# A change to a kernel

A Trainium2 kernel in Tile. Each change is traced through the code before it is run; then its result is given, and at the end why.

## The inputs

From the reference program:

~~~python
D_MODEL = 1024
BATCH = 1
SEQ = 512
DEPTH = 1
N_HEADS = 8
HEAD_DIM = 64
V_DIM = 2 * HEAD_DIM
QK_WIDTH = N_HEADS * 2 * HEAD_DIM
ATTN_WIDTH = N_HEADS * V_DIM
LRU_WIDTH = D_MODEL
LRU_BLOCKS = 8
LRU_BLOCK = LRU_WIDTH // LRU_BLOCKS
CONV_WIDTH = 4
LRU_C = 8.0
D_FF = 4 * D_MODEL
N_BUCKETS = 32
MAX_DISTANCE = 128
Q_BLOCK = 128
EPS = 1e-6
IN_WIDTH = 3 * QK_WIDTH // 2 * 0 + QK_WIDTH + QK_WIDTH + ATTN_WIDTH + 2 * LRU_WIDTH + 2 * D_MODEL
kernel_name = 'hybrid_diffattn_rglru_gated_block'
_drawn_inputs = setup_inputs
def setup_inputs(seed: int = 0) -> dict:
    key = jax.random.key(seed)
    ks = jax.random.split(key, 24)
    f32 = jnp.float32
    nrm = lambda k, shape, scale: jax.random.normal(k, shape, f32) * scale
    gain = lambda k, shape: 1.0 + 0.05 * jax.random.normal(k, shape, f32)
    x = jax.random.normal(ks[0], (BATCH, SEQ, D_MODEL), f32)
    u = jax.random.uniform(ks[15], (DEPTH, LRU_WIDTH), f32, minval=0.9, maxval=0.999)
    a0 = u ** (1.0 / LRU_C)
    lru_lambda = jnp.log(a0) - jnp.log1p(-a0)
    return {
        'x': x,
        'norm_mix_g': gain(ks[1], (DEPTH, D_MODEL)),
        'w_in': nrm(ks[2], (DEPTH, D_MODEL, IN_WIDTH), D_MODEL ** -0.5),
        'q_norm_g': gain(ks[3], (DEPTH, HEAD_DIM)),
        'k_norm_g': gain(ks[4], (DEPTH, HEAD_DIM)),
        'lambda_q1': nrm(ks[5], (DEPTH, HEAD_DIM), 0.1),
        'lambda_k1': nrm(ks[6], (DEPTH, HEAD_DIM), 0.1),
        'lambda_q2': nrm(ks[7], (DEPTH, HEAD_DIM), 0.1),
        'lambda_k2': nrm(ks[8], (DEPTH, HEAD_DIM), 0.1),
        'subln_g': gain(ks[9], (DEPTH, V_DIM)),
        'conv_w': nrm(ks[10], (DEPTH, CONV_WIDTH, LRU_WIDTH), CONV_WIDTH ** -0.5),
        'conv_b': nrm(ks[11], (DEPTH, LRU_WIDTH), 0.02),
        'w_rg_a': nrm(ks[12], (DEPTH, LRU_BLOCKS, LRU_BLOCK, LRU_BLOCK), LRU_BLOCK ** -0.5),
        'b_rg_a': nrm(ks[13], (DEPTH, LRU_BLOCKS, LRU_BLOCK), 0.02),
        'w_rg_x': nrm(ks[14], (DEPTH, LRU_BLOCKS, LRU_BLOCK, LRU_BLOCK), LRU_BLOCK ** -0.5),
        'b_rg_x': nrm(ks[16], (DEPTH, LRU_BLOCKS, LRU_BLOCK), 0.02),
        'lru_lambda': lru_lambda,
        'w_proj_attn': nrm(ks[17], (DEPTH, ATTN_WIDTH, D_MODEL), ATTN_WIDTH ** -0.5),
        'w_proj_rnn': nrm(ks[18], (DEPTH, LRU_WIDTH, D_MODEL), LRU_WIDTH ** -0.5),
        'w_out': nrm(ks[19], (DEPTH, D_MODEL, D_MODEL), D_MODEL ** -0.5),
        'norm_mlp_g': gain(ks[20], (DEPTH, D_MODEL)),
        'w_up': nrm(ks[21], (DEPTH, D_MODEL, D_FF), D_MODEL ** -0.5),
        'w_down': nrm(ks[22], (DEPTH, D_FF, D_MODEL), D_FF ** -0.5),
        'rel_bias': nrm(ks[23], (N_BUCKETS, N_HEADS), 0.5),
    }
def setup_inputs(seed=0):
    import zlib
    import numpy as np
    out = dict(_drawn_inputs(seed))
    spreads = {}
    factors = {'k_norm_g': 2.701, 'lambda_q1': 64.0, 'lambda_k2': 3.396, 'b_rg_a': 64.0, 'b_rg_x': 39.255}
    for name, (base, spread) in spreads.items():
        noise = np.random.default_rng([zlib.crc32(name.encode()), seed]).standard_normal(out[name].shape)
        drawn = base * np.exp(spread * noise) if base else spread * noise
        out[name] = __import__('jax').numpy.asarray(drawn.astype(out[name].dtype))
    for name, factor in factors.items():
        out[name] = (out[name] * factor).astype(out[name].dtype)
    return out
~~~

## The kernel

This version passes the check below. Lines that stand in the diff are not repeated here, as marked.

~~~python
import math
from contextlib import ExitStack
import numpy as np
import concourse.bass as bass
import concourse.tile as tile
from concourse import mybir
from concourse.masks import make_identity
from concourse._compat import with_exitstack
F32 = mybir.dt.float32
F32R = mybir.dt.float32r
I32 = mybir.dt.int32
AF = mybir.ActivationFunctionType
ALU = mybir.AluOpType
AX = mybir.AxisListType
P = 128
S = 512
DM = 1024
NT = S // P
KT = DM // P
NH = 8
DFF = 4096
EPS = 1e-6
LAMBDA_INIT = 0.8 - 0.6 * math.exp(0.0)
NBUCKET = 32
TW = 640
MASKED = -1e30
C_CW, C_CB, C_BA, C_BX, C_LM, C_QG, C_KG, C_SG = 0, 32, 40, 48, 56, 64, 65, 66
NSM = 67
@with_exitstack
def tile_block(ctx: ExitStack, tc: tile.TileContext, x, w_in, w_rga, w_rgx, w_pa, w_pr, w_o,
               w_up, w_dn, rel_bias, smalls, lamv, g_mix, g_mlp, onehot, out):
    nc = tc.nc
    cp = ctx.enter_context(tc.tile_pool(name="cp", bufs=1))
    dp = ctx.enter_context(tc.tile_pool(name="dp", bufs=1, space=bass.MemoryType.DRAM))
# ... lines 35 to 44 stand in the diff
            raw = wp.tile([P, a, b], F32, tag="wraw", name="wraw")
            nc.sync.dma_start(raw, src)
            hi = wp.tile([P, a, b], F32R, tag="whi", name="whi")
            A.copy(hi, raw)
            lo = wp.tile([P, a, b], F32R, tag="wlo", name="wlo")
            V.tensor_tensor(out=lo, in0=raw, in1=hi.bitcast(F32), op=ALU.subtract)
        return hi, lo
    def wcols(w, k0, c0):
        return wload(w[k0 * P:(k0 + 4) * P, c0:c0 + 256].rearrange("(k p) c -> p k c", p=P), 4, 256)
    def wrows(w, k0, c0):
        return wload(w[k0 * P:(k0 + 2) * P, c0:c0 + 512].rearrange("(k p) c -> p k c", p=P), 2, 512)
    def mm3(o, l, r, first, last):
        T.matmul(o, l[0], r[0], start=first, stop=False)
        T.matmul(o, l[0], r[1], start=False, stop=False)
        T.matmul(o, l[1], r[0], start=False, stop=last)
    def split(hi, lo, src, scale=None):
        if scale is None:
            A.copy(hi, src)
            V.tensor_tensor(out=lo, in0=src, in1=hi.bitcast(F32), op=ALU.subtract)
# ... lines 64 to 71 stand in the diff
                kk = 4 * u + k
                r = acts(kk)
# ... lines 74 to 80 stand in the diff
    G.memset(ones, 1.0)
    mhalf = cp.tile([P, 16], F32, name="mhalf")
    G.memset(mhalf, -0.5)
    def rstd_of(dst, ss, n, width):
        t = sm.tile([P, width], F32, tag="ms", name="ms")
# ... lines 86 to 98 stand in the diff
            d = [z[:, 4 * g:4 * g + 4, t * P:(t + 1) * P] for z in dst]
            split(d[0], d[1], pv)
    smt = cp.tile([P, NSM], F32, name="smt")
    with tc.tile_pool(name="p1", bufs=1) as p1:
        gb = p1.tile([P, DM], F32, name="gb")
        xs = []
        for t in range(NT):
            xt = p1.tile([P, DM], F32, tag="x", name="x", bufs=4)
            nc.sync.dma_start(xt, x[t * P:(t + 1) * P, :])
            xs.append(xt)
            if t == 0:
                G.dma_start(gb, g_mix.broadcast_to([P, DM]))
                G.dma_start(smt, smalls)
        for t in range(NT):
# ... lines 113 to 119 stand in the diff
        ts = slice(t * P, (t + 1) * P)
        return hT[0][:, k, ts], hT[1][:, k, ts]
    qg = cp.tile([P, 1], F32, name="qg")
    V.tensor_scalar(out=qg, in0=smt[:, C_QG:C_QG + 1], scalar1=0.125, scalar2=None, op0=ALU.mult)
    kg = smt[:, C_KG:C_KG + 1]
    sg = cp.tile([P, 1], F32, name="sg")
    V.tensor_scalar(out=sg, in0=smt[:, C_SG:C_SG + 1], scalar1=1.0 - LAMBDA_INIT, scalar2=None, op0=ALU.mult)
    hb = cp.tile([P, 16], F32, name="hb")
    V.tensor_scalar(out=hb, in0=smt[:, C_BA:C_BA + 16], scalar1=0.5, scalar2=None, op0=ALU.mult)
    lneg = cp.tile([P, 1], F32, name="lneg")
    sp = cp.tile([P, 3, KT], F32, name="sp")
    with tc.tile_pool(name="p2", bufs=1) as p2:
        lt = p2.tile([P, 2, 2, 64], F32, name="lt")
        G.dma_start(lt, lamv.rearrange("(o a b c) -> o a b c", o=1, a=2, b=2).broadcast_to([P, 2, 2, 64]))
        pr = p2.tile([P, 2, 64], F32, name="pr")
        V.tensor_tensor(out=pr, in0=lt[:, :, 0, :], in1=lt[:, :, 1, :], op=ALU.mult)
        ls = p2.tile([P, 2], F32, name="ls")
        V.tensor_reduce(out=ls, in_=pr, axis=AX.X, op=ALU.add)
        le = p2.tile([P, 2], F32, name="le")
        A.activation(le, ls, AF.Exp)
        V.scalar_tensor_tensor(out=lneg, in0=le[:, 1:2], scalar=-LAMBDA_INIT, in1=le[:, 0:1], op0=ALU.add, op1=ALU.subtract)
        lam = smt[:, C_LM:C_LM + KT]
        def t8(n):
            return p2.tile([P, KT], F32, name=n, tag=n)
        ab, e, den, s, s2, po, tmp, mx = (t8(n) for n in ("ab", "e", "den", "s", "s2", "po", "tmp", "mx"))
        A.activation(ab, lam, AF.Abs)
        A.activation(e, ab, AF.Exp, scale=-1.0)
        V.tensor_scalar(out=den, in0=e, scalar1=2.0, scalar2=None, op0=ALU.add)
        V.reciprocal(tmp, den)
        V.tensor_tensor(out=s, in0=e, in1=tmp, op=ALU.mult)
        V.tensor_tensor(out=s2, in0=s, in1=s, op=ALU.mult)
        V.memset(po, 1.0 / 17.0)
        for j in range(7, -1, -1):
            V.tensor_tensor(out=tmp, in0=po, in1=s2, op=ALU.mult)
            V.tensor_scalar(out=po, in0=tmp, scalar1=1.0 / (2 * j + 1), scalar2=None, op0=ALU.add)
        V.tensor_tensor(out=tmp, in0=po, in1=s, op=ALU.mult)
        V.tensor_scalar(out=mx, in0=lam, scalar1=-1.0, scalar2=0.0, op0=ALU.mult, op1=ALU.max)
        V.scalar_tensor_tensor(out=den, in0=tmp, scalar=2.0, in1=mx, op0=ALU.mult, op1=ALU.add)
        V.tensor_scalar(out=sp[:, 0, :], in0=den, scalar1=-4.0, scalar2=None, op0=ALU.mult)
        V.tensor_scalar(out=sp[:, 1, :], in0=den, scalar1=2.0, scalar2=None, op0=ALU.mult)
        oh = p2.tile([64, TW], F32, name="oh")
        G.dma_start(oh, onehot)
        rb = p2.tile([64, 32], F32, name="rb")
        G.memset(rb, 0.0)
        G.memset(rb[32:33, :], MASKED)
        G.dma_start(rb[0:NBUCKET, 0:NH], rel_bias)
        tb = p2.tile([32, TW], F32, name="tb")
        for c0, n in ((0, 512), (512, 128)):
            ps = psum("at")
            T.matmul(ps[:32, :n], rb, oh[:, c0:c0 + n], start=True, stop=True)
            V.tensor_copy(tb[:, c0:c0 + n], ps[:32, :n])
        tdram = dp.tile([NH, TW], F32, name="tdram")
        nc.sync.dma_start(tdram, tb[:NH, :])
        trep = dp.tile([NH, P * TW], F32, name="trep")
        nc.sync.dma_start(trep.rearrange("h (r y) -> h r y", r=P), tdram.rearrange("h (o y) -> h o y", o=1).broadcast_to([NH, P, TW]))
    rdram = dp.tile([NH, S], F32, name="rdram")
    es_act = ExitStack()
# ... lines 177 to 291 stand in the diff
            for a, (x0, y0) in enumerate(((0, 0), (0, 1), (1, 0))):
# ... lines 293 to 390 stand in the diff
    h2T = [fin.tile([P, KT, S], F32R, tag=f"h2T{j}", name=f"h2T{j}") for j in range(2)]
    x2, ss2 = [], []
    for t in range(NT):
        xt = fin.tile([P, DM], F32, tag="x2", name="x2", bufs=4)
# ... lines 395 to 404 stand in the diff
            mm3(ps[t], (mT[k][0][:, ts], mT[k][1][:, ts]), (u[0][:, k % 2, :], u[1][:, k % 2, :]), k == 0, k == KT - 1)
        if half == 0:
# ... lines 407 to 439 stand in the diff
                q = fin.tile([P, S], F32, tag="rsq", name="rsq", bufs=2)
                A.activation(q, r, AF.Square)
                f = 2 * j + c
                if f < 8:
                    u = fin.tile([P, 2, S], F32R, tag="up", name="up", bufs=11)
# ... lines 445 to 468 stand in the diff
    nf = np.maximum(n, 1).astype(np.float32)
    large = 16 + (np.log(nf / np.float32(16)) / np.float32(math.log(8.0)) * np.float32(16)).astype(np.int32)
    b = np.where(n < 16, n, np.minimum(large, NBUCKET - 1))
    oh = np.zeros((64, TW), np.float32)
    for y in range(TW):
        oh[b[y] if d[y] >= 0 else NBUCKET, y] = 1.0
    return oh
def kernel(**inputs):
    import concourse.bacc as _bacc
    from concourse.bass_utils import run_bass_kernel_spmd as _run
    g = {k: np.asarray(v) for k, v in inputs.items()}
    pt = lambda a: a.reshape(-1, KT, P).transpose(2, 0, 1).reshape(P, -1)
    smalls = np.concatenate([
        pt(g["conv_w"][0]), pt(g["conv_b"]), pt(g["b_rg_a"].reshape(1, DM)), pt(g["b_rg_x"].reshape(1, DM)), pt(g["lru_lambda"]),
        np.tile(g["q_norm_g"][0], 2).reshape(P, 1), np.tile(g["k_norm_g"][0], 2).reshape(P, 1), g["subln_g"][0].reshape(P, 1)], axis=1)
    lamv = np.concatenate([g["lambda_q1"][0], g["lambda_k1"][0], g["lambda_q2"][0], g["lambda_k2"][0]])
    ins = dict(x=g["x"][0], w_in=g["w_in"][0], w_rga=g["w_rg_a"][0], w_rgx=g["w_rg_x"][0], w_pa=g["w_proj_attn"][0],
               w_pr=g["w_proj_rnn"][0], w_o=g["w_out"][0], w_up=g["w_up"][0], w_dn=g["w_down"][0], rel_bias=g["rel_bias"],
               smalls=smalls, lamv=lamv, g_mix=g["norm_mix_g"], g_mlp=g["norm_mlp_g"], onehot=_onehot())
    nc = _bacc.Bacc("TRN2", target_bir_lowering=False, num_devices=1)
    arrays, args = {}, []
    for name, a in ins.items():
        a = np.ascontiguousarray(a)
        arrays[f"in_{name}_dram"] = a
        args.append(nc.dram_tensor(f"in_{name}_dram", a.shape, mybir.dt.from_np(a.dtype), kind="ExternalInput").ap())
    args.append(nc.dram_tensor("out_0_dram", (S, DM), F32, kind="ExternalOutput").ap())
    with tile.TileContext(nc) as tc:
        tile_block(tc, *args)
    r = _run(nc, [arrays], core_ids=[0])
    return r.results[0]["out_0_dram"].reshape(1, S, DM)
~~~

## The check

Each version is built for the chip and then run in the instruction-level simulator with its race detector on. The run must end, and the outputs must be finite and agree with the reference within bounds. A version can fail by a data race, a semaphore race, a deadlock, NaN or inf, wrong values, a read of memory that it has not written, or a refusal by the build. The simulator fills memory that was never written with NaN and refuses most reads of bytes that still belong to an earlier tile. Tile gives a tile its slot at its first write; tiles of one tag take their slots in the order in which the code first writes them, while other ready work may be reordered; a deadlock over slots is found when the kernel is built. The race detector takes semaphore waits and drains, with what follows from them, as order. Queue order serves between TensorE's matmuls and transposes, except in the row-tile case below; on another engine it does not order a compute instruction's write after an earlier compute instruction's read, whatever the distance. It also counts as data races, when nothing orders them, two engines on one PSUM bank and 32-partition quadrant, reads included; two matmuls from different row tiles of one tiling mode into one bank and quadrant; and two Pool instructions in which different Q7 cores both read or both write the same 16 partitions, the cores being counted from each operand's start partition. A wait on an engine's compute instruction covers its earlier compute instructions. Most reads of SBUF or PSUM bytes last written under another tensor's name are refused, padding included.

## Change 1, to the kernel above

~~~diff
--- before.py
+++ after.py
@@ -35,10 +35,15 @@
     wp = ctx.enter_context(tc.tile_pool(name="wp", bufs=3))
     hp = ctx.enter_context(tc.tile_pool(name="hp", bufs=1))
     sm = ctx.enter_context(tc.tile_pool(name="sm", bufs=4))
-    pp = ctx.enter_context(tc.tile_pool(name="pp", bufs=4, space=bass.MemoryType.PSUM))
+    es_ps = ExitStack()
+    def psum_pool(name):
+        es_ps.close()
+        return es_ps.enter_context(tc.tile_pool(name=name, bufs=1, space=bass.MemoryType.PSUM, reuse_waits="tile"))
+    pp = psum_pool("ppa")
+    nb = {"acc": 3, "at": 5}
     V, A, G, T = nc.vector, nc.scalar, nc.gpsimd, nc.tensor
     def psum(tag):
-        return pp.tile([P, 512], F32, tag=tag, name=tag)
+        return pp.tile([P, 512], F32, tag=tag, name=tag, bufs=nb[tag])
     WOFF = 400
     def wload(src, a, b):
         with tc.high_priority(offset=WOFF):
@@ -64,8 +69,8 @@
         else:
             A.activation(hi, src, AF.Copy, scale=scale)
             V.scalar_tensor_tensor(out=lo, in0=src, scalar=scale, in1=hi.bitcast(F32), op0=ALU.mult, op1=ALU.subtract)
-    def cols_proj(w, c0, acts, tag="acc"):
-        ps = [psum(tag), psum(tag)]
+    def cols_proj(w, c0, acts, done):
+        ps = [psum("acc"), psum("acc")]
         for u in range(2):
             hi, lo = wcols(w, 4 * u, c0)
             for k in range(4):
@@ -74,7 +79,22 @@
                 for c in range(2):
                     cs = slice(c * P, (c + 1) * P)
                     mm3(ps[c], (hi[:, k, cs], lo[:, k, cs]), r, kk == 0, kk == KT - 1)
-        return ps
+                if kk == KT - 1:
+                    done(ps)
+                yield 1.3
+    def run(g):
+        for _ in g:
+            pass
+    def weave(main, filler):
+        for want in main:
+            while want > 0:
+                got = next(filler, None)
+                if got is None:
+                    break
+                want -= got
+    def chain(*gs):
+        for g in gs:
+            yield from g
     ident = cp.tile([P, P], F32, name="ident")
     make_identity(nc, ident)
     ones = cp.tile([P, 1], F32, name="ones")
@@ -86,13 +106,15 @@
         V.tensor_scalar(out=t, in0=ss, scalar1=1.0 / n, scalar2=EPS, op0=ALU.mult, op1=ALU.add)
         G.tensor_tensor(out=dst, in0=t, in1=mhalf[:, :width], op=ALU.pow)
     hT = [hp.tile([P, KT, S], F32R, tag=f"hT{j}", name=f"hT{j}") for j in range(2)]
-    def norm_T(xt, ss, gb, t, dst, pool):
+    def norm_a(xt, ss, gb, pool):
         rs = sm.tile([P, 1], F32, tag="rs1", name="rs1")
         rstd_of(rs, ss, DM, 1)
         xn = pool.tile([P, DM], F32, tag="xn", name="xn", bufs=2)
         V.scalar_tensor_tensor(out=xn, in0=xt, scalar=rs, in1=gb, op0=ALU.mult, op1=ALU.mult)
+        return xn
+    def norm_b(xn, t, dst, tag):
         for g in range(2):
-            ps = psum("at")
+            ps = psum(tag)
             for b in range(4):
                 T.transpose(out=ps[:, b * P:(b + 1) * P], in_=xn[:, (4 * g + b) * P:(4 * g + b + 1) * P], identity=ident)
             pv = ps.rearrange("p (b q) -> p b q", b=4)
@@ -113,7 +135,7 @@
             ss = sm.tile([P, 1], F32, tag="ss1", name="ss1")
             sq = p1.tile([P, DM], F32, tag="sq", name="sq")
             A.activation(sq, xs[t], AF.Square, accum_out=ss)
-            norm_T(xs[t], ss, gb, t, hT, p1)
+            norm_b(norm_a(xs[t], ss, gb, p1), t, hT, "at")
     def h_act(k):
         return hT[0][:, k, :], hT[1][:, k, :]
     def h_tok(k, t):
@@ -177,115 +199,77 @@
     actp = es_act.enter_context(tc.tile_pool(name="actp", bufs=16, side="right", reuse_waits="tile"))
     es_at = ExitStack()
     wk = es_at.enter_context(tc.tile_pool(name="wk", bufs=1, reuse_waits="tile"))
-    qp = wk
     toep = []
     for h in range(NH):
         th_ = wk.tile([P, S], F32, tag=f"toep{h}", name=f"toep{h}")
         t0 = trep[h:h + 1, :]
         G.dma_start(th_, bass.AP(tensor=t0.tensor, offset=t0.offset + 127, ap=[[TW - 1, P], [1, S]]))
         toep.append(th_)
+    PT = []
+    for half in range(2):
+        PT.append([wk.tile([P, 2 + 2 * half, 256], F32R, name=f"pt{half}{z}", tag=f"pt{half}{z}") for z in range(2)])
+        for z in range(2):
+            G.memset(PT[half][z][:, 1 + 2 * half, 0:P].bitcast(F32), 0.0)
     def unit(name, dt=F32R):
         return actp.tile([P, 2, S], dt, tag="unit", name=name)
-    R, aT = [None] * KT, [None] * NH
+    R, aT, mT = [None] * KT, [None] * NH, [None] * KT
+    tgr, tga = [None] * KT, [None] * KT
     OQ, OK_, OV, OX, OG, OGA, OGR = (j * DM for j in range(7))
-    def rnn_chunk(j, rp):
-        def w2(name, dt=F32, bufs=1):
-            return rp.tile([P, S], dt, tag=name, name=name, bufs=bufs)
-        graw = rp.tile([P, 2, 2, P], F32, tag="graw", name="graw")
-        for z, wsrc in enumerate((w_rga, w_rgx)):
-            nc.sync.dma_start(graw[:, z], wsrc[2 * j:2 * j + 2].rearrange("n e f -> e n f"))
-        gw = [rp.tile([P, 2, 2, P], F32R, tag=f"gw{z}", name=f"gw{z}") for z in range(2)]
-        split(gw[0], gw[1], graw)
-        px = cols_proj(w_in, OX + 256 * j, h_act)
-        pg = cols_proj(w_in, OG + 256 * j, h_act)
-        for c in range(2):
-            t = 2 * j + c
-            p = px[c]
-            xc = w2("xc", bufs=2)
-            cw = lambda tap: smt[:, C_CW + 8 * tap + t:C_CW + 8 * tap + t + 1]
-            A.activation(xc, p, AF.Identity, scale=cw(3), bias=smt[:, C_CB + t:C_CB + t + 1])
-            for tap in range(3):
-                sh = 3 - tap
-                V.scalar_tensor_tensor(out=xc[:, sh:], in0=p[:, :S - sh], scalar=cw(tap), in1=xc[:, sh:], op0=ALU.mult, op1=ALU.add)
-            xh, xl = w2("xh", F32R), w2("xl", F32R)
-            split(xh, xl, xc)
-            th = []
-            for z in range(2):
-                ps = psum("at")
-                mm3(ps, (gw[0][:, z, c, :], gw[1][:, z, c, :]), (xh, xl), True, True)
-                tt = w2(f"tt{z}", bufs=2)
-                A.activation(tt, ps, AF.Tanh, scale=0.5, bias=hb[:, 8 * z + t:8 * z + t + 1])
-                th.append(tt)
-            w, ti = th
-            ae = w2("ae")
-            A.activation(ae, w, AF.Exp, scale=sp[:, 0, t:t + 1], bias=sp[:, 0, t:t + 1])
-            A.activation(w, w, AF.Tanh, scale=sp[:, 1, t:t + 1], bias=sp[:, 1, t:t + 1])
-            V.scalar_tensor_tensor(out=w, in0=ae, scalar=1.0, in1=w, op0=ALU.add, op1=ALU.mult)
-            V.scalar_tensor_tensor(out=ae, in0=w, scalar=2.0, in1=w, op0=ALU.subtract, op1=ALU.mult)
-            A.activation(ae, ae, AF.Sqrt, scale=-0.25)
-            V.tensor_scalar(out=w, in0=w, scalar1=-1.0, scalar2=1.0, op0=ALU.mult, op1=ALU.add)
-            V.scalar_tensor_tensor(out=xc, in0=ti, scalar=1.0, in1=xc, op0=ALU.add, op1=ALU.mult)
-            V.tensor_tensor(out=xc, in0=xc, in1=ae, op=ALU.mult)
-            V.tensor_tensor_scan(out=ae, data0=w, data1=xc, initial=0.0, op0=ALU.mult, op1=ALU.add)
-            g = pg[c]
-            c1 = math.sqrt(2.0 / math.pi)
-            q = w2("q", bufs=2)
-            A.activation(q, g, AF.Square)
-            V.tensor_scalar(out=q, in0=q, scalar1=0.044715 * c1, scalar2=c1, op0=ALU.mult, op1=ALU.add)
-            V.tensor_tensor(out=q, in0=g, in1=q, op=ALU.mult)
-            A.activation(q, q, AF.Tanh)
-            V.scalar_tensor_tensor(out=q, in0=q, scalar=1.0, in1=g, op0=ALU.add, op1=ALU.mult)
-            V.scalar_tensor_tensor(out=q, in0=q, scalar=0.5, in1=ae, op0=ALU.mult, op1=ALU.mult)
-            R[t] = rp.tile([P, 2, S], F32R, tag="R", name="R", bufs=8)
-            split(R[t][:, 0, :], R[t][:, 1, :], q)
-    def qkv_pair(j):
-        def proj(o):
+    def qkv_pair(j, qk, v):
+        def proj(o, bank):
             ws = [wcols(w_in, 4 * u, o + 256 * j) for u in range(2)]
-            bank = [psum("acc") for _ in range(2)]
             for t in range(NT):
+                if t % 2 == 0:
+                    bank.append(psum("acc"))
                 b = bank[t // 2][:, 256 * (t % 2):256 * (t % 2) + 256]
                 for k in range(KT):
                     w = ws[k // 4]
                     mm3(b, h_tok(k, t), (w[0][:, k % 4, :], w[1][:, k % 4, :]), k == 0, k == KT - 1)
-            return bank
-        qk = {}
-        for qi, o, gsc in ((0, OQ, qg), (1, OK_, kg)):
-            bank = proj(o)
-            qn = []
-            for b in bank:
-                n = wk.tile([P, S], F32, tag="qn", name="qn", bufs=4)
-                nv = n.rearrange("p (g d) -> p g d", g=8)
-                A.activation(n, b, AF.Square)
-                ss = sm.tile([P, 8], F32, tag="ss8", name="ss8")
-                V.tensor_reduce(out=ss, in_=nv, axis=AX.X, op=ALU.add)
-                rs = sm.tile([P, 8], F32, tag="rs8", name="rs8")
-                rstd_of(rs, ss, 64, 8)
-                V.tensor_tensor(out=nv, in0=b.rearrange("p (g d) -> p g d", g=8),
-                                in1=rs.rearrange("p (g o) -> p g o", o=1).broadcast_to([P, 8, 64]), op=ALU.mult)
-                qn.append(n)
-            for hh in range(2):
-                ps = psum("at")
-                for t in range(NT):
-                    c0 = 256 * (t % 2) + P * hh
-                    T.transpose(out=ps[:, t * P:(t + 1) * P], in_=qn[t // 2][:, c0:c0 + P], identity=ident)
-                d = unit("qkT")
-                split(d[:, 0, :], d[:, 1, :], ps, gsc)
-                qk[hh, qi] = d
-        vb = proj(OV)
-        v = []
-        for t2 in range(2):
-            vt = wk.tile([P, 2, 2, 256], F32R, tag="v", name="v", bufs=3)
-            split(vt[:, 0], vt[:, 1], vb[t2].rearrange("p (t c) -> p t c", t=2))
-            v.append(vt)
-        return qk, v
-    def head(h, qk, v):
-        def w2(name, bufs=1):
-            return wk.tile([P, S], F32, tag=name, name=name, bufs=bufs)
-        hh = h % 2
-        T_h = toep[h]
-        qT, kT = qk[hh, 0], qk[hh, 1]
-        av = psum("at")
-        for i in range(NT):
+                yield 2.6
+        def normed(b, qn):
+            n = wk.tile([P, S], F32, tag="qn", name="qn", bufs=4)
+            nv = n.rearrange("p (g d) -> p g d", g=8)
+            A.activation(n, b, AF.Square)
+            ss = sm.tile([P, 8], F32, tag="ss8", name="ss8")
+            V.tensor_reduce(out=ss, in_=nv, axis=AX.X, op=ALU.add)
+            rs = sm.tile([P, 8], F32, tag="rs8", name="rs8")
+            rstd_of(rs, ss, 64, 8)
+            V.tensor_tensor(out=nv, in0=b.rearrange("p (g d) -> p g d", g=8),
+                            in1=rs.rearrange("p (g o) -> p g o", o=1).broadcast_to([P, 8, 64]), op=ALU.mult)
+            qn.append(n)
+        def turn(qi, qn, gsc, hh):
+            ps = psum("at")
+            for t in range(NT):
+                c0 = 256 * (t % 2) + P * hh
+                T.transpose(out=ps[:, t * P:(t + 1) * P], in_=qn[t // 2][:, c0:c0 + P], identity=ident)
+            d = unit("qkT")
+            split(d[:, 0, :], d[:, 1, :], ps, gsc)
+            qk[hh, qi] = d
+        banks = {o: [] for o in (OQ, OK_, OV)}
+        qn = {o: [] for o in (OQ, OK_)}
+        pend = []
+        for o, qi, gsc in ((OQ, 0, qg), (OK_, 1, kg), (OV, None, None)):
+            for t, cost in enumerate(proj(o, banks[o])):
+                if t % 2 == 1:
+                    b = banks[o][t // 2]
+                    if o != OV:
+                        normed(b, qn[o])
+                    else:
+                        vt = wk.tile([P, 2, 2, 256], F32R, tag="v", name="v", bufs=4)
+                        split(vt[:, 0], vt[:, 1], b.rearrange("p (t c) -> p t c", t=2))
+                        v.append(vt)
+                if pend and t >= 2:
+                    turn(*pend.pop(0))
+                    cost += 0.45
+                yield cost
+            if o != OV:
+                pend = [(qi, qn[o], gsc, 0), (qi, qn[o], gsc, 1)]
+    def attn_pair(j, qk, v, pad):
+        st = {}
+        todo = []
+        def logits(s):
+            hh, i = s // NT, s % NT
+            qT, kT = qk[hh, 0], qk[hh, 1]
             n = P * (i + 1)
             N = max(256, n)
             lg = [psum("at"), psum("at")]
@@ -293,98 +277,227 @@
                 for c in range(2):
                     r = slice(64 * c, 64 * c + 64)
                     T.matmul(lg[c][:, :N], qT[r, x0, i * P:(i + 1) * P], kT[r, y0, :N], start=a == 0, stop=a == 2)
+            st[s] = lg
+        def soft_a(s):
+            hh, i = s // NT, s % NT
+            n = P * (i + 1)
+            lg = st[s]
             mx = sm.tile([P, 2], F32, tag="mx", name="mx")
-            pe = [w2("pe", 4), w2("pe", 4)]
-            for c in range(2):
-                V.tensor_tensor_reduce(out=pe[c][:, :n], in0=lg[c][:, :n], in1=T_h[:, 384 - P * i:512], scale=1.0, scalar=-3e38,
-                                       op0=ALU.add, op1=ALU.max, accum_out=mx[:, c:c + 1])
+            pe = [wk.tile([P, S], F32, tag="pe", name="pe", bufs=6) for _ in range(2)]
+            for c in range(2):
+                V.tensor_tensor_reduce(out=pe[c][:, :n], in0=lg[c][:, :n], in1=toep[2 * j + hh][:, 384 - P * i:512], scale=1.0,
+                                       scalar=-3e38, op0=ALU.add, op1=ALU.max, accum_out=mx[:, c:c + 1])
             nm = sm.tile([P, 2], F32, tag="nm", name="nm")
             V.tensor_scalar(out=nm, in0=mx, scalar1=-1.0, scalar2=None, op0=ALU.mult)
             sums = sm.tile([P, 2], F32, tag="sums", name="sums")
             for c in range(2):
                 A.activation(pe[c][:, :n], pe[c][:, :n], AF.Exp, bias=nm[:, c:c + 1], accum_out=sums[:, c:c + 1])
+            st[s] = pe, sums
+        def soft_b(s):
+            n = P * (s % NT + 1)
+            pe, sums = st[s]
             rc = sm.tile([P, 2], F32, tag="rc", name="rc")
             V.reciprocal(rc, sums)
             r2 = sm.tile([P, 1], F32, tag="r2", name="r2")
             V.tensor_scalar(out=r2, in0=rc[:, 1:2], scalar1=lneg, scalar2=None, op0=ALU.mult)
             V.tensor_scalar(out=pe[0][:, :n], in0=pe[0][:, :n], scalar1=rc[:, 0:1], scalar2=None, op0=ALU.mult)
             V.scalar_tensor_tensor(out=pe[0][:, :n], in0=pe[1][:, :n], scalar=r2, in1=pe[0][:, :n], op0=ALU.mult, op1=ALU.add)
+            st[s] = pe[0]
+        def turn(s):
+            i = s % NT
             tp = psum("at")
             for b in range(i + 1):
-                T.transpose(out=tp[:, b * P:(b + 1) * P], in_=pe[0][:, b * P:(b + 1) * P], identity=ident)
-            tv = tp[:, :n].rearrange("p (b q) -> p b q", b=i + 1)
+                T.transpose(out=tp[:, b * P:(b + 1) * P], in_=st[s][:, b * P:(b + 1) * P], identity=ident)
+            tv = tp[:, :P * (i + 1)].rearrange("p (b q) -> p b q", b=i + 1)
             half, qs = i // 2, slice((i % 2) * P, (i % 2) * P + P)
             pt = PT[half]
             split(pt[0][:, :i + 1, qs], pt[1][:, :i + 1, qs], tv)
+        def av(s):
+            hh, i = s // NT, s % NT
+            half = i // 2
+            pt = PT[half]
+            if half == 0:
+                st["av", hh] = psum("at")
+            o = st["av", hh]
+            for k in range(i + 1):
+                vt = v[k // 2]
+                mm3(o[:, 256 * half:256 * half + 256], (vt[:, 0, k % 2, P * hh:P * hh + P], vt[:, 1, k % 2, P * hh:P * hh + P]),
+                    (pt[0][:, k, :], pt[1][:, k, :]), k == 0, k == i)
+        def post_a(hh):
+            o = st["av", hh]
+            of = wk.tile([P, S], F32, tag="of", name="of", bufs=2)
+            sq = wk.tile([P, S], F32, tag="osq", name="osq")
+            A.copy(of, o)
+            A.activation(sq, o, AF.Square)
+            st["of", hh] = of, sq
+        def post_b(hh):
+            of, sq = st["of", hh]
+            ps = psum("at")
+            for t in range(NT):
+                T.matmul(ps[:, t:t + 1], sq[:, t * P:(t + 1) * P], ones, start=True, stop=True)
+            rs = sm.tile([P, NT], F32, tag="rs4", name="rs4")
+            rstd_of(rs, ps[:, :NT], P, NT)
+            G.dma_start(rdram[2 * j + hh, :].rearrange("(t p) -> p t", p=P), rs)
+        def post_c(hh):
+            rb_ = wk.tile([P, S], F32, tag="rb", name="rb")
+            G.dma_start(rb_, rdram[2 * j + hh:2 * j + hh + 1, :].broadcast_to([P, S]))
+            st["rb", hh] = rb_
+        def post_d(hh):
+            of = st["of", hh][0]
+            V.tensor_tensor(out=of, in0=of, in1=st["rb", hh], op=ALU.mult)
+            h = 2 * j + hh
+            aT[h] = unit("aT")
+            split(aT[h][:, 0, :], aT[h][:, 1, :], of, sg)
+        acts = {}
+        def at(step, f, *a):
+            acts.setdefault(step, []).append((f, a))
+        for s in range(2 * NT):
+            hh, i = s // NT, s % NT
+            at(s, logits, s)
+            at(s, soft_a, s)
+            at(s + 1, soft_b, s)
+            at(s + 2, turn, s)
             if i % 2 == 1:
-                for k in range(i + 1):
-                    vt = v[k // 2]
-                    mm3(av[:, 256 * half:256 * half + 256], (vt[:, 0, k % 2, P * hh:P * hh + P], vt[:, 1, k % 2, P * hh:P * hh + P]),
-                        (pt[0][:, k, :], pt[1][:, k, :]), k == 0, k == i)
-        of, sq = w2("of"), w2("osq")
-        A.copy(of, av)
-        A.activation(sq, av, AF.Square)
-        ps = psum("at")
-        for t in range(NT):
-            T.matmul(ps[:, t:t + 1], sq[:, t * P:(t + 1) * P], ones, start=True, stop=True)
-        rs = sm.tile([P, NT], F32, tag="rs4", name="rs4")
-        rstd_of(rs, ps[:, :NT], P, NT)
-        G.dma_start(rdram[h, :].rearrange("(t p) -> p t", p=P), rs)
-        rb_ = w2("rb")
-        G.dma_start(rb_, rdram[h:h + 1, :].broadcast_to([P, S]))
-        V.tensor_tensor(out=of, in0=of, in1=rb_, op=ALU.mult)
-        aT[h] = unit("aT")
-        split(aT[h][:, 0, :], aT[h][:, 1, :], of, sg)
-    trp = [None] * KT
-    tga = [None] * KT
-    def gate(dst, j, off):
-        ps = cols_proj(w_in, off + 256 * j, h_act)
-        u = unit("gate", F32)
-        for c in range(2):
-            A.activation(u[:, c, :], ps[c], AF.Tanh, scale=0.5)
-            dst[2 * j + c] = u[:, c, :]
-    mT = [None] * KT
-    def y_attn(j):
-        ps = cols_proj(w_pa, 256 * j, lambda k: (aT[k][:, 0, :], aT[k][:, 1, :]))
-        for c in range(2):
-            d = tga[2 * j + c]
-            V.scalar_tensor_tensor(out=d, in0=d, scalar=1.0, in1=ps[c], op0=ALU.add, op1=ALU.mult)
-    def y_rnn(j, mh):
-        ps = cols_proj(w_pr, 256 * j, lambda k: (R[k][:, 0, :], R[k][:, 1, :]))
-        for c in range(2):
-            t = 2 * j + c
-            m = trp[t]
-            V.scalar_tensor_tensor(out=m, in0=m, scalar=1.0, in1=ps[c], op0=ALU.add, op1=ALU.mult)
-            V.tensor_tensor(out=m, in0=m, in1=tga[t], op=ALU.add)
-            mT[t] = mh[0][:, t, :], mh[1][:, t, :]
-            split(mT[t][0], mT[t][1], m, 0.5)
-    PT = []
-    for half in range(2):
-        PT.append([wk.tile([P, 2 + 2 * half, 256], F32R, name=f"pt{half}{z}", tag=f"pt{half}{z}") for z in range(2)])
-        for z in range(2):
-            G.memset(PT[half][z][:, 1 + 2 * half, 0:P].bitcast(F32), 0.0)
-    qkv = qkv_pair(0)
+                at(s + 3, av, s)
+            if i == 3:
+                at(s + 3, post_a, hh)
+                at(s + 4, post_b, hh)
+                at(s + 5, post_c, hh)
+                at(s + 6, post_d, hh)
+        order = [post_d, post_c, post_b, av, post_a, turn, logits, soft_a, soft_b]
+        for step in sorted(acts):
+            for f, a in sorted(acts[step], key=lambda z: order.index(z[0])):
+                f(*a)
+            yield pad
+    def rnn_chunk(j, rp):
+        def w2(name, dt=F32, bufs=2):
+            return rp.tile([P, S], dt, tag=name, name=name, bufs=bufs)
+        graw = rp.tile([P, 2, 2, P], F32, tag="graw", name="graw")
+        for z, wsrc in enumerate((w_rga, w_rgx)):
+            nc.sync.dma_start(graw[:, z], wsrc[2 * j:2 * j + 2].rearrange("n e f -> e n f"))
+        gw = [rp.tile([P, 2, 2, P], F32R, tag=f"gw{z}", name=f"gw{z}") for z in range(2)]
+        c1 = math.sqrt(2.0 / math.pi)
+        d = [dict() for _ in range(2)]
+        def conv(px):
+            split(gw[0], gw[1], graw)
+            for c in range(2):
+                t, p = 2 * j + c, px[c]
+                cw = lambda tap: smt[:, C_CW + 8 * tap + t:C_CW + 8 * tap + t + 1]
+                xc = d[c]["xc"] = w2("xc")
+                A.activation(xc, p, AF.Identity, scale=cw(3), bias=smt[:, C_CB + t:C_CB + t + 1])
+                for tap in range(3):
+                    sh = 3 - tap
+                    V.scalar_tensor_tensor(out=xc[:, sh:], in0=p[:, :S - sh], scalar=cw(tap), in1=xc[:, sh:], op0=ALU.mult, op1=ALU.add)
+                d[c]["x2"] = w2("xh", F32R), w2("xl", F32R)
+                split(*d[c]["x2"], xc)
+        def gelu_a(pg):
+            for c in range(2):
+                q = d[c]["q"] = w2("q")
+                d[c]["g"] = pg[c]
+                A.activation(q, pg[c], AF.Square)
+            for c in range(2):
+                q = d[c]["q"]
+                V.tensor_scalar(out=q, in0=q, scalar1=0.044715 * c1, scalar2=c1, op0=ALU.mult, op1=ALU.add)
+                V.tensor_tensor(out=q, in0=d[c]["g"], in1=q, op=ALU.mult)
+        def gates():
+            for c in range(2):
+                t = 2 * j + c
+                th = []
+                for z in range(2):
+                    ps = psum("at")
+                    mm3(ps, (gw[0][:, z, c, :], gw[1][:, z, c, :]), d[c]["x2"], True, True)
+                    tt = w2(f"tt{z}")
+                    A.activation(tt, ps, AF.Tanh, scale=0.5, bias=hb[:, 8 * z + t:8 * z + t + 1])
+                    th.append(tt)
+                d[c]["th"] = th
+                ae = d[c]["ae"] = w2("ae")
+                A.activation(ae, th[0], AF.Exp, scale=sp[:, 0, t:t + 1], bias=sp[:, 0, t:t + 1])
+                A.activation(th[0], th[0], AF.Tanh, scale=sp[:, 1, t:t + 1], bias=sp[:, 1, t:t + 1])
+        def gelu_b():
+            for c in range(2):
+                q = d[c]["q"]
+                A.activation(q, q, AF.Tanh)
+                V.scalar_tensor_tensor(out=q, in0=q, scalar=1.0, in1=d[c]["g"], op0=ALU.add, op1=ALU.mult)
+        def lru():
+            for c in range(2):
+                (w, ti), ae, xc = d[c]["th"], d[c]["ae"], d[c]["xc"]
+                V.scalar_tensor_tensor(out=w, in0=ae, scalar=1.0, in1=w, op0=ALU.add, op1=ALU.mult)
+                V.scalar_tensor_tensor(out=ae, in0=w, scalar=2.0, in1=w, op0=ALU.subtract, op1=ALU.mult)
+                V.tensor_scalar(out=w, in0=w, scalar1=-1.0, scalar2=1.0, op0=ALU.mult, op1=ALU.add)
+                V.scalar_tensor_tensor(out=xc, in0=ti, scalar=1.0, in1=xc, op0=ALU.add, op1=ALU.mult)
+            for c in range(2):
+                A.activation(d[c]["ae"], d[c]["ae"], AF.Sqrt, scale=-0.25)
+        def scan():
+            for c in range(2):
+                (w, ti), ae, xc, q = d[c]["th"], d[c]["ae"], d[c]["xc"], d[c]["q"]
+                V.tensor_tensor(out=xc, in0=xc, in1=ae, op=ALU.mult)
+                V.tensor_tensor_scan(out=ae, data0=w, data1=xc, initial=0.0, op0=ALU.mult, op1=ALU.add)
+                V.scalar_tensor_tensor(out=q, in0=q, scalar=0.5, in1=ae, op0=ALU.mult, op1=ALU.mult)
+                t = 2 * j + c
+                R[t] = rp.tile([P, 2, S], F32R, tag="R", name="R", bufs=8)
+                split(R[t][:, 0, :], R[t][:, 1, :], q)
+        yield from cols_proj(w_in, OX + 256 * j, h_act, conv)
+        yield from cols_proj(w_in, OG + 256 * j, h_act, gelu_a)
+        gates()
+        gelu_b()
+        yield 2.6
+        lru()
+        yield 0
+        scan()
+        yield 0
+    def gate(dst, off):
+        for j in range(4):
+            def done(ps, j=j):
+                u = unit("gate", F32)
+                for c in range(2):
+                    A.activation(u[:, c, :], ps[c], AF.Tanh, scale=0.5)
+                    dst[2 * j + c] = u[:, c, :]
+            yield from cols_proj(w_in, off + 256 * j, h_act, done)
+    def y_attn():
+        for j in range(4):
+            def done(ps, j=j):
+                for c in range(2):
+                    d = tga[2 * j + c]
+                    V.scalar_tensor_tensor(out=d, in0=d, scalar=1.0, in1=ps[c], op0=ALU.add, op1=ALU.mult)
+            yield from cols_proj(w_pa, 256 * j, lambda k: (aT[k][:, 0, :], aT[k][:, 1, :]), done)
+    def y_rnn(mh):
+        for j in range(4):
+            def done(ps, j=j):
+                for c in range(2):
+                    t = 2 * j + c
+                    m = tgr[t]
+                    V.scalar_tensor_tensor(out=m, in0=m, scalar=1.0, in1=ps[c], op0=ALU.add, op1=ALU.mult)
+                    V.tensor_tensor(out=m, in0=m, in1=tga[t], op=ALU.add)
+                    mT[t] = mh[0][:, t, :], mh[1][:, t, :]
+                    split(mT[t][0], mT[t][1], m, 0.5)
+            yield from cols_proj(w_pr, 256 * j, lambda k: (R[k][:, 0, :], R[k][:, 1, :]), done)
+    qk, v = {}, []
+    run(qkv_pair(0, qk, v))
+    ga = gate(tga, OGA)
     for j in range(4):
-        head(2 * j, *qkv)
-        head(2 * j + 1, *qkv)
+        nqk, nv = {}, []
         if j < 3:
-            qkv = qkv_pair(j + 1)
+            fill = qkv_pair(j + 1, nqk, nv)
+            weave(attn_pair(j, qk, v, 2.6), fill)
+            run(fill)
+        else:
+            weave(attn_pair(j, qk, v, 2.6), ga)
+        qk, v = nqk, nv
     es_at.close()
-    es_rp = ExitStack()
-    rp = es_rp.enter_context(tc.tile_pool(name="rp", bufs=1, reuse_waits="tile"))
-    for j in range(4):
-        rnn_chunk(j, rp)
-    for j in range(4):
-        gate(tga, j, OGA)
-    for j in range(4):
-        y_attn(j)
-    for j in range(4):
-        gate(trp, j, OGR)
-    mh = [hp.tile([P, KT, S], F32R, tag=f"hT{j}", name=f"mT{j}") for j in range(2)]
-    for j in range(4):
-        y_rnn(j, mh)
-    es_rp.close()
+    pp = psum_pool("ppb")
+    nb = {"acc": 5, "at": 3}
+    with tc.tile_pool(name="rp", bufs=1, reuse_waits="tile") as rp:
+        fill = chain(ga, y_attn())
+        for j in range(4):
+            for cost in rnn_chunk(j, rp):
+                weave(iter([1.0 if cost else 5.2]), fill)
+        run(fill)
+        run(gate(tgr, OGR))
+        mh = [hp.tile([P, KT, S], F32R, tag=f"hT{j}", name=f"mT{j}") for j in range(2)]
+        run(y_rnn(mh))
     es_act.close()
+    pp = psum_pool("ppc")
+    nb = {"acc": 8}
     fin = ctx.enter_context(tc.tile_pool(name="fin", bufs=1, reuse_waits="tile"))
     gb2 = fin.tile([P, DM], F32, name="gb2")
     nc.sync.dma_start(gb2, g_mlp.broadcast_to([P, DM]))
@@ -395,10 +508,25 @@
         nc.sync.dma_start(xt, x[t * P:(t + 1) * P, :])
         x2.append(xt)
         ss2.append(sm.tile([P, 2], F32, tag="ss2", name="ss2"))
+    def add_x2(ps, t, half):
+        cs = slice(512 * half, 512 * half + 512)
+        V.tensor_tensor(out=x2[t][:, cs], in0=ps, in1=x2[t][:, cs], op=ALU.add)
+        sq = fin.tile([P, S], F32, tag="relu", name="sq2", bufs=2)
+        A.activation(sq, x2[t][:, cs], AF.Square, accum_out=ss2[t][:, half:half + 1])
+    def norm2_a(t):
+        s1 = sm.tile([P, 1], F32, tag="ss1", name="ssx")
+        V.tensor_tensor(out=s1, in0=ss2[t][:, 0:1], in1=ss2[t][:, 1:2], op=ALU.add)
+        return norm_a(x2[t], s1, gb2, fin)
+    def up_mm(ps, us, ts):
+        for c in range(2):
+            cs = slice(c * P, (c + 1) * P)
+            for k in range(KT):
+                u = us[k // 4]
+                mm3(ps[c][:, ts], (u[0][:, k % 4, cs], u[1][:, k % 4, cs]), (h2T[0][:, k, ts], h2T[1][:, k, ts]), k == 0, k == KT - 1)
+    xn2 = [None] * NT
     for half in range(2):
-        cs = slice(512 * half, 512 * half + 512)
+        us = [wrows(w_o, 2 * u, 512 * half) for u in range(4)]
         ps = [psum("acc") for _ in range(NT)]
-        us = [wrows(w_o, 2 * u, 512 * half) for u in range(4)]
         def mm(t, k):
             u = us[k // 2]
             ts = slice(t * P, (t + 1) * P)
@@ -407,33 +535,27 @@
             for k in range(KT):
                 for t in range(NT):
                     mm(t, k)
-        for t in range(NT):
-            if half == 1:
+            for t in range(NT):
+                add_x2(ps[t], t, 0)
+        else:
+            for t in range(NT):
                 for k in range(KT):
                     mm(t, k)
-            V.tensor_tensor(out=x2[t][:, cs], in0=ps[t], in1=x2[t][:, cs], op=ALU.add)
-            sq = fin.tile([P, S], F32, tag="m", name="sq2", bufs=2)
-            A.activation(sq, x2[t][:, cs], AF.Square, accum_out=ss2[t][:, half:half + 1])
-            if half == 1:
-                s1 = sm.tile([P, 1], F32, tag="ss1", name="ssx")
-                V.tensor_tensor(out=s1, in0=ss2[t][:, 0:1], in1=ss2[t][:, 1:2], op=ALU.add)
-                norm_T(x2[t], s1, gb2, t, h2T, fin)
+                add_x2(ps[t], t, 1)
+                xn2[t] = norm2_a(t)
+                if t > 0:
+                    norm_b(xn2[t - 1], t - 1, h2T, "acc")
+    early = []
+    for j in range(1):
+        us = [wcols(w_up, 4 * u, 256 * j) for u in range(2)]
+        ps = [psum("acc"), psum("acc")]
+        up_mm(ps, us, slice(0, 256))
+        early.append((ps, us))
+        if j == 0:
+            norm_b(xn2[3], 3, h2T, "acc")
     for ch in range(2):
         up = []
-        for j in range(8):
-            f0 = 2048 * ch + 256 * j
-            if ch == 0 and j < 2:
-                ps = [psum("acc"), psum("acc")]
-                us = [wcols(w_up, 4 * u, f0) for u in range(2)]
-                for hf in range(2):
-                    ts = slice(256 * hf, 256 * hf + 256)
-                    for c in range(2):
-                        cs = slice(c * P, (c + 1) * P)
-                        for k in range(KT):
-                            u = us[k // 4]
-                            mm3(ps[c][:, ts], (u[0][:, k % 4, cs], u[1][:, k % 4, cs]), (h2T[0][:, k, ts], h2T[1][:, k, ts]), k == 0, k == KT - 1)
-            else:
-                ps = cols_proj(w_up, f0, lambda k: (h2T[0][:, k, :], h2T[1][:, k, :]))
+        def relu2(ps, j):
             for c in range(2):
                 r = fin.tile([P, S], F32, tag="relu", name="relu", bufs=2)
                 A.activation(r, ps[c], AF.Relu)
@@ -445,24 +567,39 @@
                     u = u[:, 0, :], u[:, 1, :]
                 else:
                     if f == 8:
-                        uh = [hp.tile([P, KT, S], F32R, tag=f"hT{z}", name=f"upT{z}") for z in range(2)]
+                        uh[:] = [hp.tile([P, KT, S], F32R, tag=f"hT{z}", name=f"upT{z}") for z in range(2)]
                     u = uh[0][:, f - 8, :], uh[1][:, f - 8, :]
                 split(u[0], u[1], q)
                 up.append(u)
+        uh = []
+        for j in range(8):
+            if ch == 0 and j < 1:
+                ps, us = early[j]
+                up_mm(ps, us, slice(256, 512))
+                relu2(ps, j)
+            else:
+                run(cols_proj(w_up, 2048 * ch + 256 * j, lambda k: (h2T[0][:, k, :], h2T[1][:, k, :]), lambda ps: relu2(ps, j)))
         for half in range(2):
             cs = slice(512 * half, 512 * half + 512)
-            ps = [psum("at") for _ in range(NT)]
+            us = []
+            ps = [psum("acc") for _ in range(NT)]
+            def mm(f, t):
+                hi, lo = us[f // 2]
+                ts = slice(t * P, (t + 1) * P)
+                mm3(ps[t], (up[f][0][:, ts], up[f][1][:, ts]), (hi[:, f % 2, :], lo[:, f % 2, :]), f == 0, f == 15)
             for u in range(8):
-                hi, lo = wrows(w_dn, 16 * ch + 2 * u, 512 * half)
-                for k in range(2):
-                    f = 2 * u + k
-                    for t in range(NT):
-                        ts = slice(t * P, (t + 1) * P)
-                        mm3(ps[t], (up[f][0][:, ts], up[f][1][:, ts]), (hi[:, k, :], lo[:, k, :]), f == 0, f == 15)
+                us.append(wrows(w_dn, 16 * ch + 2 * u, 512 * half))
+                if u < 6:
+                    for f in (2 * u, 2 * u + 1):
+                        for t in range(NT):
+                            mm(f, t)
             for t in range(NT):
+                for f in range(12, 16):
+                    mm(f, t)
                 V.tensor_tensor(out=x2[t][:, cs], in0=ps[t], in1=x2[t][:, cs], op=ALU.add)
                 if ch == 1:
                     nc.sync.dma_start(out[t * P:(t + 1) * P, cs], x2[t][:, cs])
+    es_ps.close()
 def _onehot():
     d = 511 - np.arange(TW)
     n = np.maximum(d, 0)
~~~

### Trace

1. The hunks, in order.
- The PSUM pool `pp` (4 `acc` + 4 `at`) becomes successive pools through `psum_pool`: `ppa` 3+5, `ppb` 5+3, `ppc` `acc` 8.
- `cols_proj` becomes a generator with a `done` callback; `run`, `weave` and `chain` are new.
- `norm_T` is split into `norm_a` and `norm_b(xn, t, dst, tag)`.
- The attention and recurrent sections become generators: `qkv_pair`, `attn_pair`, `rnn_chunk`, `gate`, `y_attn`, `y_rnn`. `pe` goes to 6 bufs, `v` to 4, `of` to 2, and most `rp` tags to 2.
- `ga` is advanced in the last attention pair and finished after `ppb` opens.
- The output projection runs with `add_x2`, `norm2_a` and a delayed `norm_b(..., "acc")`.
- One early `up_mm` group covers tokens 0..255.
- The down projection runs its last four `f` per token, from `acc`.

2. PSUM space. Each tile is [P, 512] F32, 2048 bytes, one bank. 3+5, 5+3 and 8 each fill the 8 banks. `psum` looks up `pp` and `nb` when called, and both are rebound in the same function, so the closure sees the new ones. No excess.

3. `actp` has 16 units. In pair 2 there are 4 `qkT` for pair 2, 4 for pair 3 and up to 6 `aT`: 14. In pair 3 there are 4 `qkT`, 8 `aT` and up to 4 gate units: 16. Later, 4 `tga` units, 4 `tgr` units and 8 `aT` make 16, the `qkT` being dead. `v` holds 2 for this pair and 2 for the next, and `bufs=4` covers it. These close.

4. Attention order. For s=1, `av` runs at step 4 on `PT[0]`, and `turn(2)` also falls at step 4 but writes `PT[1]`. The next overwrite of `PT[0]` is `turn(4)` at step 6. `av(3)` at step 6 comes before `turn(4)` by `order`, and it reads `PT[1]`. `st["av", hh]` is made at the half-0 call and read by `post_a` at s+3, after `av` in `order`. Every name is filled before it is read. `toep` and the zeroed triangles of `PT` are written before the loops. `soft_b` replaces `st[s]` with `pe[0]`, and `turn` reads that one step later. The values stay the same.

5. Does `ga` cross the closing of `ppa`? `attn_pair(3)` has steps 0..13, since s=7 has `post_d` at 13: 14 yields of 2.6. Each takes two yields of 1.3 from `ga`: 28. Each `cols_proj` yields 8 times, so `ga` stops inside j=3 after kk=3, with two `acc` tiles of `ppa` half accumulated. `pp = psum_pool("ppb")` then closes `ppa`, and `fill` later writes kk=4..7 into those tiles. Whether the release waits for accessors traced after the close, under `reuse_waits="tile"`, is not shown by any printed line. The Trainium skill does not say. This stays a risk and is not counted as a finding.

6. `rnn_chunk` in `ppb`. `px` and `pg` need 4 `acc` tiles and the filler up to 2 more, against 5. `pg` is read until `gelu_b`. The filler's next `acc` tile comes after `pg` only when its previous pair is done, and `px` is released by `conv`, which depends on nothing later. No cycle is visible there.

7. The output projection, half 0. `us = [wrows(w_o, 2 * u, 512 * half) for u in range(4)]` asks for four `whi` and four `wlo` tiles from `wp`, which has `bufs=3`. us[3] therefore needs the slot of us[0]. us[0] serves k=0 and k=1. The k loop is outer, so `mm(0..3, 0)` and `mm(0..3, 1)` need only us[0], and after them its slot is free. Half 0 closes.

8. Half 1. The t loop is outer. us[3] serves k=6,7 and again needs the slot of us[0]. The readers of us[0] are `mm(t,0)` and `mm(t,1)` for t=0,1,2,3. `mm(0,6)` thus needs `mm(3,1)` to have run. Is that already a cycle? In the old code it is not. `mm(1,0)`, `mm(2,0)` and `mm(3,0)` write other banks and wait for nothing from t=0, so the scheduler may issue them before `mm(0,6)`. The four `acc` tiles of the half came one after another in first-write order, and `norm_T` took its tiles from tag `at`, which did not stand between them.

9. The same question for the new code. First writes of tag `acc` in half 1, in code order:
- t=0: `mm(0,0)` writes ps[0].
- t=1: `mm(1,0)` writes ps[1]; then `add_x2(ps[1], 1, 1)`, `norm2_a(1)` and `norm_b(xn2[0], 0, h2T, "acc")`, whose transposes first-write two new `acc` tiles, A and B.
- t=2: `mm(2,0)` writes ps[2].
- t=3: ps[3], after the two tiles of `norm_b(xn2[1], ...)`.
`ps = [psum("acc") for _ in range(NT)]` does not reserve a place, because a slot is given at the first write and one tag's first writes keep code order. `mm(2,0)` therefore cannot go before the transposes into A and B.

10. What do those transposes need? They read `xn2[0]`, written in `norm_a` from `x2[0]` and the sum of `ss2[0]`. That needs `add_x2(ps[0], 0, 1)`, which reads ps[0] after `mm(0,7)`. `mm(0,6)` and `mm(0,7)` read us[3]. The chain is:
- `mm(2,0)` after the transposes of `norm_b(xn2[0])`, by the order of tag `acc`;
- these after `xn2[0]`, after `add_x2(ps[0], 0, 1)`, after `mm(0,6)`;
- `mm(0,6)` after the write of us[3] hi and lo;
- that write after the release of us[0], of 3 slots;
- the release after `mm(2,0)` and `mm(3,0)`, readers of us[0].
The chain returns to `mm(2,0)`. The eight `acc` banks do not help, since the block is order in the tag and not lack of banks. `high_priority` in `wload` cannot make a fourth slot either. The half-0 weights do not loosen it, as they only take slots earlier.

11. Can anything break the cycle? `wload` takes `whi` and `wlo` from `wp` with no own `bufs`, so the count is 3. The release of us[0] covers every accessor. No copy of `xn2[0]` exists that avoids k=6,7, because the sum of squares covers the whole second half. The cycle holds.

12. The remaining places. In the early group, `up_mm` for tokens 0..255 needs `norm_b` of t=0,1 only, and `norm_b(xn2[3], ...)` follows before the second half reads tokens 384..511. Two `xn` slots suffice, as xn2[2] waits only for the transposes of xn2[0]. In the down loop, us[6] and us[7] are live together while earlier ones are released in turn, which fits 3 slots. `relu2` fills `uh` through `uh[:]` before it is used at f=8.

13. Forecast. The cycle of steps 9 and 10 exists on every schedule and would be found over the slots when the kernel is built, before any simulation. The crossing of `ppa` in step 5 is only possible trouble and depends on an unseen release rule. A deadlock is expected in half 1 of the output projection.

Verdict before the run: it deadlocks (chance of passing: 7 in 100).

### Result

The version deadlocked.

~~~text
DeadlockException: Deadlock detected!
Tile whi_5267 (needed by I-5268, InstTensorCopy from kernel.py::53) is waiting for a slot of tag 'whi' (without tag= or offset=, a tile's tag is its name) of pool 'wp' (bufs=3); all of that tag's slots are held by whi_5249, whi_5255, whi_5261.
Tile wraw_5597 (needed by I-5598, InstDMACopy from kernel.py::51) is waiting for a slot of tag 'wraw' (without tag= or offset=, a tile's tag is its name) of pool 'wp' (bufs=3); all of that tag's slots are held by wraw_5265, wraw_5457, wraw_5463.
If the tiles on a line above must be live at the same time, raise bufs= for their tag or give some of them another tag.
  line 632, in kernel: with tile.TileContext(nc) as tc:
~~~

## Trying a fix

Steps 9 and 10 already found this fault. `whi_5267` is us[3] of half 1; its holders 5249, 5255 and 5261 are us[0] to us[2]. `wraw_5597`, from a later load, only queues behind it: `wraw_5265` is us[3]'s own raw tile, awaiting that copy.

~~~diff
--- before.py
+++ after.py
@@ -540,5 +540,8 @@
         else:
             for t in range(NT):
-                for k in range(KT):
+                for k in range(2):
+                    mm(t, k)
+            for t in range(NT):
+                for k in range(2, KT):
                     mm(t, k)
                 add_x2(ps[t], t, 1)
~~~

All four ps tiles are now first written, and all readers of us[0] issued, before any transpose takes an `acc` tile, so us[0] is released without k=6 or 7. Each bank still accumulates k from 0 to 7. SBUF and PSUM totals stay unchanged. The remaining risk is what the deadlock hid, chiefly the half-finished gate tiles of step 5 crossing from `ppa` to `ppb`; the build named no tile from there. Chance of passing: 77 in 100.

The patched version passed the check.

The pass confirms that issuing the `mm(t, k)` calls for k 0 and 1 of all four t first breaks the circle; the patched version was not run on a chip. It cures the fault for the check and keeps all 8 `acc` banks. In code order, token block 0 no longer finishes before blocks 1 to 3 begin; with three slots for the four weight tiles of the half, no schedule could have allowed that. Passing `"at"` to the delayed `norm_b` calls, with banks set aside in `nb`, is another place to mend, untested.

## Why change 1 failed

The deciding rule is the one stated with the check: Tile gives a tile its slot at its first write, and tiles of one tag are first written in code order.

On a chip. The build stops while the instructions are being ordered, so no program exists and nothing reaches a chip.

The trace in hindsight. The forecast of a deadlock was right, by the real cause; steps 8 to 10 decided it. The count in step 5 holds: 14 steps times two yields is 28, so `ga` stops in j=3 after kk=3. The `ppa` crossing that it left open also stands in the patched version, which passes, so it does not fail this check. Step 13 rightly kept it as only possible. The banks and `xn` slots of steps 6 and 12 are unchanged in the patched version and pass too.

To carry over. When a change moves a tile to a tag whose other tiles are first written around it, write out that tag's first-write order and check whether a later one must precede the release of a slot, in this or another full tag, for which an earlier one waits, directly or through other work. Here the full tag is `whi`, with four live weights on three slots.
